# A change to a kernel

A Trainium2 kernel in raw Bass. Each change is traced through the code before it is run; then its result is given, and at the end why.

## The inputs

From the reference program:

~~~python
D_MODEL = 1024
BATCH = 1
SEQ = 1024
DEPTH = 1
DEC_BATCH = 8
DEC_SEQ = 8
PAST_LEN = 512
PAGE_SIZE = 128
D_MIX = D_MODEL
D_SSM = D_MIX // 2
D_ATTN = D_MIX - D_SSM
SSM_GROUP = 16
N_SSM_GROUPS = D_SSM // SSM_GROUP
SSM_STATE = 64
DT_MIN = 1e-3
DT_MAX = 1e-1
HEAD_DIM = 64
N_HEADS = D_ATTN // HEAD_DIM
D_IN = D_SSM + 3 * D_ATTN + N_HEADS
Q_BLOCK = 128
N_EXPERTS = 64
TOP_K = 6
N_EXPERT_GROUPS = 8
TOPK_GROUPS = 4
D_EXPERT = 256
D_SHARED = 256
ROUTED_SCALE = 2.5
MOE_BLOCK = 128
EPS = 1e-6
kernel_name = 'hymba_s5_fox_moe_adaln_step'
~~~

The reference program's inputs, by name, type and shape:

~~~text
x_prompt: float32 [1, 1024, 1024]
x_sample: float32 [8, 8, 1024]
c_prompt: float32 [1, 1024]
c_sample: float32 [8, 1024]
cache_k: float32 [1, 40, 128, 8, 64]
cache_v: float32 [1, 40, 128, 8, 64]
cache_logf: float32 [1, 40, 128, 8]
state_ssm_re: float32 [1, 8, 32, 64]
state_ssm_im: float32 [1, 8, 32, 64]
page_table: int32 [8, 4]
w_ada: float32 [1, 1024, 6144]
b_ada: float32 [1, 6144]
g_norm1: float32 [1, 1024]
w_in: float32 [1, 1024, 2056]
b_fgate: float32 [1, 8]
ssm_lambda_re: float32 [1, 32, 64]
ssm_lambda_im: float32 [1, 32, 64]
ssm_log_step: float32 [1, 32]
ssm_b_re: float32 [1, 32, 64, 16]
ssm_b_im: float32 [1, 32, 64, 16]
ssm_c_re: float32 [1, 32, 16, 64]
ssm_c_im: float32 [1, 32, 16, 64]
ssm_d: float32 [1, 32, 16]
w_glu: float32 [1, 512, 512]
b_glu: float32 [1, 512]
g_ssm_out: float32 [1, 512]
g_attn_out: float32 [1, 512]
w_out: float32 [1, 1024, 1024]
g_norm2: float32 [1, 1024]
w_router: float32 [1, 1024, 64]
router_bias: float32 [1, 64]
w_exp_gate: float32 [1, 64, 1024, 256]
w_exp_up: float32 [1, 64, 1024, 256]
w_exp_down: float32 [1, 64, 256, 1024]
w_sh_gate: float32 [1, 1024, 256]
w_sh_up: float32 [1, 1024, 256]
w_sh_down: float32 [1, 256, 1024]
g_final: float32 [1024]
w_ada_final: float32 [1024, 2048]
b_ada_final: float32 [2048]
~~~

## The kernel

This version passes the check below. Parts that the changes do not touch are left out, as marked.

~~~python
from contextlib import ExitStack
import numpy as np
import concourse.bass as bass
from concourse import mybir
ALU = mybir.AluOpType
ACT = mybir.ActivationFunctionType
F32 = mybir.dt.float32
BF16 = mybir.dt.bfloat16
I32 = mybir.dt.int32
AX = mybir.AxisListType
P = 128
D = 1024
KD = D // P
SEQ = 1024
# ... lines 15 to 17 left out
NS = NSEQ * CH
T = SEQ + NS
NT = 9
# ... lines 21 to 30 left out
PAST = PAGES * PAGE
E = 64
TOPK = 6
TOPG = 4
FE = 256
# ... lines 36 to 41 left out
NEG = -1e30
MAGIC = 12582912.0
# ... lines 44 to 49 stand in the diff
PI_SAFE = 3.1415925
# ... lines 51 to 56 stand in the diff
        self.count = [0] * len(filled)
        self.use = {}
    def fill(self, pe, key, s):
        if self.count[s]:
            pe.wait_ge(self.drained[s], self.count[s])
        self.count[s] += 1
        self.use[key] = (s, self.count[s])
    def full(self, ins, key):
        ins.then_inc(self.filled[self.use[key][0]], 1)
    def wait_full(self, eng, key):
        s, n = self.use[key]
        eng.wait_ge(self.filled[s], n)
    def empty(self, ins, key):
        ins.then_inc(self.drained[self.use[key][0]], 1)
    def wait_empty(self, eng, key):
        s, n = self.use[key]
        eng.wait_ge(self.drained[s], n)
def hymba_program(nc, ap, out):
    ctx = ExitStack()
    with ctx:
        def sem(name):
            return ctx.enter_context(nc.semaphore(name))
        arena_t = ctx.enter_context(nc.sbuf_tensor("arena", [P, 48928], F32))
# ... lines 80 to 86 stand in the diff
            if dt != F32:
                v = v.bitcast(dt)
            names = "abcd"[:len(shape)]
            if len(shape) > 1:
                v = v.rearrange(f"p ({' '.join(names)}) -> p {' '.join(names)}", **dict(zip(names[1:], shape[1:])))
            return v
        tail_at = [0]
        def small(*shape, dt=F32, parts=P):
            n = int(np.prod(shape))
            n4 = n if dt != BF16 else (n + 1) // 2
            at = tail_at[0]
# ... lines 98 to 106 left out
        slot = [psum[:, 0:2, :].rearrange("p a b -> p (a b)"), psum[:, 2:4, :].rearrange("p a b -> p (a b)")] + [psum[:, b, :] for b in range(4, 8)]
        slots = Slots([sem(f"slot_filled{i}") for i in range(6)], [sem(f"slot_drained{i}") for i in range(6)])
        ident = small(P)
        iota_row = small(P)
        iota_part = small(1)
        ones_col = small(1)
# ... lines 113 to 140 left out
        BS = arena(34336, GP, 2, 2, NST)
# ... lines 142 to 226 left out
        ring = arena(4096, RING, 3, KD * FE)
        x_rows = arena(0, 2, D)
        xTs = arena(2048, 2, KD, P)
        y_buf = arena(31776, 2, D)
# ... lines 231 to 238 left out
        rank = arena(36640, NT, E)
# ... lines 240 to 244 left out
        cnt = arena(38296, E)
        nblk = arena(38360, E)
        ends = arena(38424, E)
        below = arena(38488, E)
        r_bias = arena(38552, E)
        blk_expert = arena(38616, 1)
        blk_base = arena(38617, 1)
        blk_tmp = arena(38618, 1)
        pad_row = arena(38619, 1)
        denom = arena(38620, NT)
        n_pairs_t = arena(38629, 1, parts=1).bitcast(I32)
        slot_cols = arena(38716, 2, 5)
# ... lines 257 to 285 stand in the diff
        N_PACK = 45
        N_PHYS = ap["cache_k"].shape[1]
# ... lines 288 to 323 left out
        pool_step = sem("pool_step")
# ... lines 325 to 327 left out
        e_table = sem("e_table")
# ... lines 329 to 335 stand in the diff
        x_var = sem("x_var")
# ... lines 337 to 357 left out
        (ones_set, fg_exp, ss_root, smp_pool, gate_ready, rows_stored, o_done, o_sq, x1_ready, x1_sq, xn2_ready, rstd2_ready, h2_ready, scores_ready,
         sh_gu_out, sh_h, ys2_ready, routed, blocks_ready, table_ready, shared_stored, ld_rb, ld_shared, idx_mm, turned, gu_done,
         ht_turned, down_done, onehot_ready, idx_read, xt_copied, h_done, ht_copied, y_act, y_dve, scatter_done, idx_done, g_done,
         rank_step, slot_step, row_step, pool_tick, scattered, routed_done, rows_ready, x2_ready, x2_sq, y_out_ready, pad_scores, cols_ready) = (sem(n) for n in (
            "ones_set fg_exp ss_root smp_pool gate_ready rows_stored o_done o_sq x1_ready x1_sq xn2_ready rstd2_ready h2_ready scores_ready "
# ... lines 363 to 370 stand in the diff
        def dlink(ins):
            steps["dve"] += 1
            ins.then_inc(dve_step, 1)
            nc.vector.wait_ge(dve_step, steps["dve"])
# ... lines 375 to 378 left out
        def plink(ins):
            steps["pool"] += 1
            ins.then_inc(pool_step, 1)
            nc.gpsimd.wait_ge(pool_step, steps["pool"])
        def store(eng, dst, src, s=None, n=16):
            if s is None:
                n_stored[0] += 16
                eng.dma_start(dst, src).then_inc(stored, 16)
            else:
                eng.dma_start(dst, src).then_inc(s, 16)
# ... lines 389 to 396 left out
        def _(pe):
# ... lines 398 to 623 left out
            def turn_keys(b):
                pe.wait_ge(ld_page[b % 2], 16 * PAGES * (b // 2 + 1))
                for j in range(KA):
                    s_, at = ((1, 0), (1, PAST), (2, 0), (3, 0))[j]
# ... lines 628 to 736 left out
            def shared_down(t):
# ... lines 738 to 744 left out
                for n in range(2):
                    for k in range(2):
                        ins = pe.matmul(slot[t % 2][0:rows(t), n * 512:(n + 1) * 512], hTs[:, k, 0:rows(t)], sh_d[:, k, n * 512:(n + 1) * 512], start=(k == 0), stop=(k == 1))
                full(ins, ("YS2", t))
            for s_ in (idx_mm, turned, gu_done, ht_turned, down_done):
                pe.sem_inc(s_, 2)
# ... lines 751 to 765 stand in the diff
                            ins = pe.matmul(slot[0][:, i * E:(i + 1) * E], tri if j == i else ones_b, sel_b[:, j, :], start=(j == 0), stop=(j == i))
                    full(ins, "RK")
                    fill(pe, "CN", 5)
# ... lines 769 to 782 stand in the diff
            slots.wait_empty(pe, ("HS", 8))
# ... lines 784 to 786 left out
            n_pairs = pe.value_load(n_pairs_t[0:1, 0:1], min_val=1, max_val=MAXPAIR)
            def turn(b, par, gathers):
                pe.wait_ge(gathered[par], gathers * 16)
                pe.wait_ge(xt_copied, b + 1)
# ... lines 791 to 838 stand in the diff
                for smp in range(2):
                    fill(pe, ("FR", q, smp), smp)
                    for k in range(KD):
                        s_ = fin_s_cols[:, q, k, :] if smp else src[:, c + k, 0:1].to_broadcast([P, P])
                        ins = pe.transpose(slot[smp][0:NS if smp else P, k * P:(k + 1) * P], s_, ident)
                    full(ins, ("FR", q, smp))
        @block.vector
        def _(dve):
            full, empty = slots.wait_full, slots.empty
            tt, ts, stt, cp = dve.tensor_tensor, dve.tensor_scalar, dve.scalar_tensor_tensor, dve.tensor_copy
            def cmul(dr, di, ar, ai, br, bi, t, sign=1):
                dlink(tt(t, ai, bi, ALU.mult))
                dlink(tt(dr, ar, br, ALU.mult))
                dlink(tt(dr, dr, t, ALU.subtract))
# ... lines 853 to 855 left out
                    dlink(tt(di, di, t, ALU.add))
# ... lines 857 to 863 stand in the diff
            dlink(cp(prm, slot[0][:, 128:176]))
# ... lines 865 to 970 left out
            for q in range(8):
                full(dve, ("BS", q))
                dst = BS[:, 2 * q:2 * q + 2].rearrange("p g a r n -> p g r a n")
# ... lines 974 to 1007 left out
                    modulate(("X", t - 1), t - 1, slot[(t - 1) % 2], lambda k, t_=t - 1: tile_of(hT, t_, k), a1, lambda k: mod_t[:, k])
            modulate(("X", 8), 8, slot[0], lambda k: tile_of(hT, 8, k), a1, lambda k: mod_t[:, k])
# ... lines 1010 to 1015 left out
            for q in range(4):
                gs = slice(4 * q, 4 * q + 4)
# ... lines 1018 to 1201 left out
            dlink(ts(ssq, ssq, 1.0 / D, EPS, ALU.mult, ALU.add))
            dve.sem_inc(x_var, 1)
            dve.wait_ge(x_std, NT + 2)
            dlink(dve.reciprocal(rstd, rstd))
# ... lines 1206 to 1211 stand in the diff
            dlink(tt(biased, scores, r_bias.unsqueeze(1).to_broadcast([P, NT, E]), ALU.add))
            for t in range(NT):
# ... lines 1214 to 1241 left out
            dve.sem_inc(routed, 1)
# ... lines 1243 to 1258 left out
            empty(tt(rank, rk, sel_f, ALU.mult), "RK")
            slots.wait_empty(dve, "RK")
            dlink(ts(sel_f, sel_f, -1.0, None, ALU.add))
            dlink(tt(rank, rank, sel_f, ALU.add))
# ... lines 1263 to 1268 stand in the diff
            dlink(dve.tensor_tensor_scan(ends, ones_col.to_broadcast([P, E]), nblk, 0.0, ALU.mult, ALU.add))
            dlink(ts(below, ends, iota_part[:, 0:1], None, ALU.is_le))
            dlink(dve.tensor_reduce(blk_expert, below, AX.X, ALU.add))
            dlink(tt(below, below, nblk, ALU.mult))
# ... lines 1273 to 1316 stand in the diff
            loop_step = [0]
# ... lines 1318 to 1332 stand in the diff
                rlink(stt(slot_v[:, 1:2], slot_cols[:, par, 1:2], float(P), slot_cols[:, par, 0:1], ALU.mult, ALU.add), slot_step, i0 + 2)
# ... lines 1334 to 1342 stand in the diff
                by_f = lambda a: a.rearrange("r (p k) -> r p k", k=2)
                tt(h_row[:, par, :].rearrange("r (k p) -> r p k", k=2), by_f(e_g[:, par, :]), by_f(slot[2 + par][:, FE:2 * FE]), ALU.mult).then_inc(h_done, 1)
            def hidden_out(b):
                dve.wait_ge(ht_turned, b + 3)
                dve.wait_ge(down_done, b + 2)
                cp(hTs.rearrange("p k c -> p (k c)"), slot[4][:, 0:2 * P]).then_inc(ht_copied, 1)
# ... lines 1349 to 1353 left out
            slot_index(2, 0)
            rank_rows(3, 1)
            hidden(0, 0)
            hidden_out(0)
# ... lines 1358 to 1377 stand in the diff
            dve.wait_ge(rows_ready, 1)
# ... lines 1379 to 1385 stand in the diff
                    m = rows(t - 1)
                    dve.wait_ge(x2_sq, t)
                    ts(ssq[0:m, t - 1:t], ssq[0:m, t - 1:t], 1.0 / D, EPS, ALU.mult, ALU.add).then_inc(x_var, 1)
                if t >= 2:
                    i = t - 2
                    m, s_ = rows(i), int(i == 8)
                    dve.wait_ge(x_std, NT + 3 + i)
                    dlink(dve.reciprocal(rstd[0:m, i:i + 1], rstd[0:m, i:i + 1]))
                    stt(x1[0:m, i, :], x1[0:m, i, :], rstd[0:m, i:i + 1], fin_rows[0:m, 2 + s_, :], ALU.mult, ALU.mult).then_inc(y_scaled, 1)
        @block.scalar
        def _(act):
# ... lines 1397 to 1456 left out
            for q in range(8):
                for smp in range(2):
# ... lines 1459 to 1461 left out
                    dst = (y8 if smp else y)[:, :, groups_of(q)[0]:8 * (q // 2 + 1):2, :].rearrange("p t g i -> p g t i")
# ... lines 1463 to 1600 left out
            for t in range(NT):
# ... lines 1602 to 1606 left out
                f(sh_u[t % 2][0:m, :], slot[2 + t % 2][0:m, FE:2 * FE], ACT.Copy).then_inc(sh_gu_out, 1)
# ... lines 1608 to 1614 left out
                if t >= 2:
                    act.wait_ge(stored_ys[t % 2], 16 * (t // 2))
# ... lines 1617 to 1620 left out
            act.sem_inc(xt_copied, 1)
            act.sem_inc(y_act, 1)
            act.wait_ge(table_ready, 4)
            n_pairs = act.value_load(n_pairs_t[0:1, 0:1], min_val=1, max_val=MAXPAIR)
            def rows_turned(b, par):
                act.wait_ge(turned, b + 3)
                act.wait_ge(gu_done, b + 1)
                f(xTs[:, par].rearrange("p k c -> p (k c)"), slot[0], ACT.Copy).then_inc(xt_copied, 1)
            def gate(b, par):
                act.wait_ge(gu_done, b + 3)
                act.wait_ge(h_done, b + 1)
                f(e_g[:, par, :], slot[2 + par][:, 0:FE], ACT.Silu).then_inc(g_done, 1)
            rows_turned(0, 0)
# ... lines 1634 to 1649 stand in the diff
                    m = NS if smp else P
                    empty(f(fin_rows[0:m, 2 * q + smp, :], slot[smp][0:m, :], ACT.Copy), ("FR", q, smp))
# ... lines 1652 to 1664 left out
                    f(rstd[0:m, t - 1:t], ssq[0:m, t - 1:t], ACT.Sqrt).then_inc(x_std, 1)
# ... lines 1666 to 1672 stand in the diff
            pool.iota(iota_part, pattern=[[0, 1]], base=0, channel_multiplier=1, allow_small_or_imprecise_dtypes=True).then_inc(consts, 1)
            plink(pool.memset(ones_col, 1.0))
            plink(pool.memset(ones_b, 1.0))
            pool.affine_select(out=tri, in_=ones_b, compare_op=ALU.is_gt, fill=0.0, base=0, pattern=[[1, P]], channel_multiplier=-1).then_inc(consts, 1)
            plink(pool.memset(causal, 0.0))
            pool.affine_select(out=causal, in_=causal, compare_op=ALU.is_ge, fill=NEG, base=0, pattern=[[-1, P]], channel_multiplier=1).then_inc(consts, 1)
# ... lines 1679 to 1684 left out
            pool.tensor_copy(pack2[32:48, :].rearrange("g (a n) -> g a n", a=2), step_raw.unsqueeze(2).to_broadcast([GP, 2, NST])).then_inc(consts, 1)
# ... lines 1686 to 1717 left out
            pool.sem_inc(scatter_done, 2)
            pool.wait_ge(table_ready, 4)
            n_pairs = pool.value_load(n_pairs_t[0:1, 0:1], min_val=1, max_val=MAXPAIR)
            pool.wait_ge(rows_stored, 1)
            def gather(b, par):
                pool.wait_ge(idx_done, b + 1)
                pool.wait_ge(turned, b + 1)
                pool.sem_inc(pool_tick, 1)
                pool.indirect_dma_start(x_rows[:, par, :], None, h2_dram, bass.IndirectOffsetOnAxis(ap=g_idx[:, par:par + 1], axis=0)).then_inc(gathered[par], 16)
            gather(0, 0)
            gather(1, 1)
# ... lines 1729 to 1745 stand in the diff
                pool.wait_ge(y_scaled, t + 1)
                pool.tensor_tensor(x1[0:m, t, :], x1[0:m, t, :], fin_rows[0:m, 4 + s_, :], ALU.add).then_inc(y_out_ready, 1)
        @block.sync
        def _(sp):
            dma = sp.dma_start
            vec = lambda a, n: a.rearrange("l (c p) -> (l c) p", p=P) if n else a.rearrange("(c p) -> c p", p=P)
            dma(cond[0:1, :], ap["c_prompt"]).then_inc(ld["cond"], 16)
            dma(cond[1:NM, :], ap["c_sample"]).then_inc(ld["cond"], 16)
            def load_ada(n):
# ... lines 1755 to 1762 left out
                dma(ada_w[:, n % 2], src.rearrange("(k p) n -> p k n", p=P)[:, q * KPER:(q + 1) * KPER, :]).then_inc(ld_ada[n % 2], 16)
            load_ada(0)
            load_ada(1)
            at = 0
            for name, n in (("b_ada", 48), ("b_ada_final", 16), ("g_norm1", 8), ("g_norm2", 8), ("g_final", 8), ("b_glu", 4), ("g_ssm_out", 4), ("g_attn_out", 4)):
                dma(pack[at:at + n, :], vec(ap[name], name not in ("b_ada_final", "g_final"))).then_inc(ld["pack"], 16)
                at += n
            dma(pack2[0:16, :], ap["ssm_lambda_re"].rearrange("l (g a) n -> (l g) (a n)", a=2)).then_inc(ld["pack"], 16)
            dma(pack2[16:32, :], ap["ssm_lambda_im"].rearrange("l (g a) n -> (l g) (a n)", a=2)).then_inc(ld["pack"], 16)
            dma(step_raw, ap["ssm_log_step"].rearrange("l (g a) -> (l g) a", a=2)).then_inc(ld["step"], 16)
# ... lines 1773 to 1819 left out
            for t in range(NT):
                slots.wait_empty(sp, ("KT", t))
                dst = out["k_prompt"][0, 0].rearrange("t h d -> t (h d)")[t * P:(t + 1) * P] if t < 8 else out["k_sample"][0].rearrange("b s h d -> (b s) (h d)")
                store(sp, dst, k_tok[0:rows(t), t % 2, :], stored_k[t % 2])
                slots.wait_empty(sp, ("V", t))
                dst = out["v_prompt"][0, 0].rearrange("t h d -> t (h d)")[t * P:(t + 1) * P] if t < 8 else out["v_sample"][0].rearrange("b s h d -> (b s) (h d)")
# ... lines 1826 to 1844 left out
            for b in range(NSEQ):
# ... lines 1846 to 1853 left out
                dma(v_new[:, b % 2, :], v[b * CH:(b + 1) * CH, 8, :]).then_inc(ld_vnew[b % 2], 16)
                load_pages(b, vpg, "cache_v", ld_vpage)
                if 3 <= b < 7:
# ... lines 1857 to 1859 left out
                    dma(w_out[:, k0:k0 + 2, :], ap["w_out"][0].rearrange("(k p) n -> p k n", p=P)[:, k0:k0 + 2, :]).then_inc(ld["wout"], 16)
# ... lines 1861 to 1863 left out
            dma(w_router, ap["w_router"][0].rearrange("(k p) n -> p k n", p=P)).then_inc(ld["router"], 16)
            slots.wait_full(sp, "SR")
            dma(x1[:, 0:8, :], ap["x_prompt"][0].rearrange("(c t) d -> c t d", t=CH)).then_inc(ld_res, 16)
            dma(x1[0:NS, 8, :], ap["x_sample"].rearrange("b s d -> (b s) d")).then_inc(ld_res, 16)
            slots.wait_full(sp, ("OT", 8))
            slots.wait_full(sp, ("OT", 7))
            dma(sh_gu[:, :, 0:FE], ap["w_sh_gate"][0].rearrange("(k p) n -> p k n", p=P)).then_inc(ld_shared, 16)
            dma(sh_gu[:, :, FE:], ap["w_sh_up"][0].rearrange("(k p) n -> p k n", p=P)).then_inc(ld_shared, 16)
            dma(sh_d, ap["w_sh_down"][0].rearrange("(k p) n -> p k n", p=P)).then_inc(ld_shared, 16)
            slots.wait_full(sp, ("W", NT - 1, 1))
            dma(r_bias, ap["router_bias"].to_broadcast([P, E])).then_inc(ld_rb, 16)
            for t in range(NT):
                sp.wait_ge(h2_ready, t + 1)
                store(sp, h2_dram[t * P:t * P + rows(t), :], h2_row[0:rows(t), t % 2, :], stored_h2[t % 2])
# ... lines 1878 to 1921 stand in the diff
                store(sp, dst, x1[0:rows(t), t, :])
# ... lines 1923 to 1950 left out
~~~

## The check

Each version is built for the chip and then run in the instruction-level simulator with its race detector on. The run must end, and the outputs must be finite and agree with the reference within bounds. A version can fail by a data race, a semaphore race, a deadlock, NaN or inf, wrong values, a read of memory that it has not written, or a refusal by the build. The simulator fills memory that was never written with NaN and refuses most reads of bytes that still belong to an earlier tile.

## Change 1, to the kernel above

~~~diff
--- before.py
+++ after.py
@@ -44,6 +44,8 @@
 MAXPAIR = (T * TOPK // P + E + 1) // 2
 RING = 4
 MAXBLK = 128
+LANE = 32
+CAPS = (10, 9, 9, 8, 8, 7) + (6,) * 5 + (5,) * 11 + (4,) * 8 + (3,) * 16 + (2,) * 14 + (1,) * 4
 TWO_PI = 2.0 * np.pi
 C1 = 6.28125
 C2 = TWO_PI - C1
@@ -51,6 +53,41 @@
 IN_COLS = DA + 3 * DA + H
 def rows(t):
     return P if t < 8 else NS
+def sorted_rounds():
+    left = {m: [r for r in range(E) if CAPS[r] % 4 == m] for m in range(4)}
+    items = [[r] for r in left[0]]
+    while left[1] and left[3]:
+        items.append([left[3].pop(0), left[1].pop()] if CAPS[left[3][0]] > 4 else [left[1].pop(0), left[3].pop()])
+    for m in (1, 2):
+        while len(left[m]) > 1:
+            items.append([left[m].pop(0), left[m].pop()])
+    assert not (left[1] + left[2] + left[3]) and sum(CAPS) % 4 == 0
+    length = lambda it: -(-sum(CAPS[r] for r in it) // 4)
+    order, rounds, ahead = [], [], 0
+    while items:
+        it = min(items, key=lambda it: (abs(ahead + length(it) - len(it) - 1), len(it) if len(order) % 2 else -len(it), CAPS[it[0]]))
+        items.remove(it)
+        ahead += length(it) - len(it)
+        a, cap_a = len(order), CAPS[it[0]]
+        order += it
+        rounds += [[(0, 4, a, 4 * i)] for i in range(cap_a // 4)]
+        if len(it) == 2:
+            n, m = cap_a % 4, CAPS[it[1]] % 4
+            low, high = (n, a, cap_a - n), (m, a + 1, 0)
+            if n < m:
+                low, high = high, low
+            rounds.append([(0, low[0], *low[1:]), (low[0], n + m, *high[1:])])
+            rounds += [[(0, 4, a + 1, m + 4 * i)] for i in range(CAPS[it[1]] // 4)]
+    return order, rounds
+ORDER, ROUNDS = sorted_rounds()
+NR = len(ROUNDS)
+LAST_ROUND = [max(b for b, gs in enumerate(ROUNDS) if any(g[2] == k for g in gs)) for k in range(E)]
+assert NR % 2 == 0 and LAST_ROUND[E - RING] <= NR - 2
+def col_tiles(b):
+    gs = ROUNDS[b]
+    if len(gs) == 1 or gs[0][1] == 2 and gs[1][1] == 4:
+        return [g[:3] for g in gs]
+    return [(lane, lane + 1, g[2]) for g in gs for lane in range(g[0], g[1])]
 class Slots:
     def __init__(self, filled, drained):
         self.filled, self.drained = filled, drained
@@ -80,7 +117,7 @@
         tail_t = ctx.enter_context(nc.sbuf_tensor("tail", [P, 4280], F32))
         psum = ctx.enter_context(nc.psum_tensor("psum", [P, 8, 512], F32))
         h2_dram = nc.dram_tensor("h2_rows", (T, D), F32, kind="Internal").ap()
-        y_dram = nc.dram_tensor("moe_rows", (T + P, D), F32, kind="Internal").ap()
+        y_dram = nc.dram_tensor("moe_rows", (2 * (T + P), D), F32, kind="Internal").ap()
         def arena(at, *shape, dt=F32, parts=P):
             n = int(np.prod(shape))
             v = arena_t[0:parts, at:at + (n if dt != BF16 else (n + 1) // 2)]
@@ -257,29 +294,30 @@
         slot_v = arena(38636, 3)
         g_idx = arena(38644, 2).bitcast(I32)
         s_idx = arena(38646, 2).bitcast(I32)
-        blk_rank = arena(38648, 2, NT)
-        tok_cols = arena(38668, 2, NT, 5, dt=BF16)
+        blk_rank = arena(38832, 2, 2, NT)
+        tok_cols = arena(38736, 2, NT, 10, dt=BF16)
         onehot = arena(28672, 2, NT, P, dt=BF16)
         xb = x_buf.rearrange("p a b -> p (a b)")
         tok_all = xb[:, 0:1440].bitcast(BF16).rearrange("p (t e c) -> p t e c", t=NT, e=E)
         base_t = xb[:, 1440:1568]
         expert_i = xb[0:1, 1568:1696].bitcast(I32)
-        ring_i = arena(35488, MAXBLK, parts=1).bitcast(I32)
-        blk_ord = arena(38727, 1)
-        blk_ring = arena(38728, 1)
-        ord_expert = arena(38729, 1)
-        ord_release = arena(38730, 1)
-        filled_experts = arena(35744, E)
-        order_i = arena(35616, MAXBLK, parts=1).bitcast(I32)
-        ord_i = arena(35808, MAXBLK, parts=1).bitcast(I32)
-        release_i = arena(35936, MAXBLK, parts=1).bitcast(I32)
-        row_all = arena(36064, MAXBLK)
-        w_all = arena(36192, MAXBLK)
+        sorted_i = arena(35488, E, parts=1).bitcast(I32)
+        cap_row = arena(35552, E)
+        key_row = arena(35616, E)
+        key_col = arena(35680, 1)
+        rank_col = arena(35681, 1)
+        cap_col = arena(35682, 1)
+        rank_is = arena(35684, E, dt=BF16)
+        expert_id = arena(35716, P, dt=BF16)
+        row_off = arena(35780, 4)
+        row_all = arena(36064, NR + MAXBLK)
+        w_all = arena(36264, NR + MAXBLK)
         hTs = xb[:, 1696:1952].rearrange("p (k c) -> p k c", k=2)
         y_zero_src = arena(30720, D)
         y_zero = y_zero_src
         fin_rows = arena(21536, 6, D)
         y_rows = arena(4352, NT, D)
+        y_rows2 = [arena(13568 + D * t, D) if t < 5 else arena(27680 + D * (t - 5), D) for t in range(NT)]
         sq_junk2 = y_buf[:, 0, :]
         CHUNKS = [(0, 512), (512, 1024), (1024, T)]
         ATT = [(i, h) for h in range(H) for i in range(8)]
@@ -329,7 +367,6 @@
         s5_mats = sem("s5_mats")
         k_ready = sem("k_ready")
         cs_ready = sem("cs_ready")
-        cs_zero = sem("cs_zero")
         ada_used = sem("ada_used")
         mod_done = sem("mod_done")
         x_sq = sem("x_sq")
@@ -363,8 +400,8 @@
             "sh_gu_out sh_h ys2_ready routed blocks_ready table_ready shared_stored ld_rb ld_shared idx_mm turned gu_done "
             "ht_turned down_done onehot_ready idx_read xt_copied h_done ht_copied y_act y_dve scatter_done idx_done g_done "
             "rank_step slot_step row_step pool_tick scattered routed_done rows_ready x2_ready x2_sq y_out_ready pad_scores cols_ready").split())
-        ld_ring = [sem(f"ld_ring{i}") for i in range(RING)]
-        weights_in = sem("weights_in")
+        ld_gu = [sem(f"ld_gu{i}") for i in range(RING)]
+        ld_down = [sem(f"ld_down{i}") for i in range(RING)]
         gathered, stored_h2, stored_ys = ([sem(f"{n}{i}") for i in range(2)] for n in "gathered stored_h2 stored_ys".split())
         ld_y = [sem(f"ld_y{t}") for t in range(NT)]
         steps = {"dve": 0, "act": 0, "pool": 0}
@@ -751,15 +788,16 @@
             def index(b, par):
                 pe.wait_ge(onehot_ready, b + 1)
                 pe.wait_ge(idx_read, b + 1)
+                n = 10 if isinstance(b, int) and b < NR and len(ROUNDS[b]) == 2 else 5
                 for i in range(NT):
-                    ins = pe.matmul(slot[5][:, 0:5], onehot[:, par, i, :], tok_cols[:, par, i, :], start=(i == 0), stop=(i == NT - 1))
+                    ins = pe.matmul(slot[5][:, 0:n], onehot[:, par, i, :], tok_cols[:, par, i, 0:n], start=(i == 0), stop=(i == NT - 1))
                 ins.then_inc(idx_mm, 1)
             for t in range(1, NT):
                 if t > 1:
                     shared_gate_up(t)
                 shared_down(t - 1)
                 if t == 4:
-                    pe.wait_ge(routed, 1)
+                    pe.wait_ge(routed, 2)
                     fill(pe, "RK", 0)
                     for i in range(NT):
                         for j in range(i + 1):
@@ -769,14 +807,20 @@
                     for i in range(NT):
                         ins = pe.matmul(slot[5][:, 0:E], ones_b, sel_b[:, i, :], start=(i == 0), stop=(i == NT - 1))
                     full(ins, "CN")
-                if t == 6:
+                if t == 5:
                     pe.wait_ge(blocks_ready, 1)
+                    fill(pe, "PM", 5)
+                    pe.matmul(slot[5][:, 0:E], expert_id[0:E, :], rank_is[0:E, :], start=True, stop=True)
+                    ins = pe.transpose(slot[5][:, E:2 * E], cap_col[0:E, :].to_broadcast([E, P]), ident[0:E, 0:E])
+                    full(ins, "PM")
+                if t == 7:
+                    pe.wait_ge(blocks_ready, 2)
                     fill(pe, "BT", 1)
-                    for i, col in enumerate((blk_base, blk_expert, blk_ord, blk_ring, ord_expert, ord_release)):
+                    for i, col in enumerate((blk_base, blk_expert)):
                         ins = pe.transpose(slot[1][:, i * P:(i + 1) * P], col.to_broadcast([P, P]), ident)
                     full(ins, "BT")
             slots.wait_empty(pe, "BT")
-            slots.wait_empty(pe, "CN")
+            slots.wait_empty(pe, "PM")
             index(0, 0)
             index(1, 1)
             shared_down(NT - 1)
@@ -791,48 +835,58 @@
                 for k in range(KD):
                     ins = pe.transpose(slot[0][:, k * P:(k + 1) * P], x_rows[:, par, k * P:(k + 1) * P], ident)
                 ins.then_inc(turned, 1)
-            def place(b):
-                n = pe.value_load(ord_i[0:1, bass.ds(b, 1)], min_val=0, max_val=E - 1)
-                at = bass.ds(pe.value_load(ring_i[0:1, bass.ds(b, 1)], min_val=0, max_val=RING - 1), 1)
-                pe.wait_ge(weights_in, n + 1)
-                return at
-            def gate_up(b, par, at):
+            def weights_of(b, par, pair, s_, n):
+                if isinstance(b, int) and b < NR:
+                    for k in sorted({g[2] for g in ROUNDS[b]}):
+                        pe.wait_ge(s_[k % RING], n * (k // RING + 1))
+                    return [(lo * LANE, hi * LANE, RING - 1 - k % RING) for lo, hi, k in col_tiles(b)]
+                pe.wait_ge(s_[par], pair * n + n * (E // RING + 1))
+                return [(0, P, RING - 1 - par)]
+            def gate_up(b, par, pair=0):
                 pe.wait_ge(xt_copied, b + 2)
                 pe.wait_ge(h_done, b + 1)
+                tiles = weights_of(b, par, pair, ld_gu, 32)
                 for k in range(KD):
-                    gu = ring[:, at, 0:2, k * FE:(k + 1) * FE].rearrange("p a u n -> p (a u) n")
-                    ins = pe.matmul(slot[2 + par].rearrange("p (u n) -> p u n", u=2), xTs[:, par, k, :], gu, start=(k == 0), stop=(k == KD - 1))
+                    for lo, hi, at in tiles:
+                        gu = ring[:, at, 0:2, k * FE:(k + 1) * FE]
+                        ins = pe.matmul(slot[2 + par][lo:hi, :].rearrange("p (u n) -> p u n", u=2), xTs[:, par, k, lo:hi], gu, start=(k == 0), stop=(k == KD - 1))
                 ins.then_inc(gu_done, 1)
+            def down(b, par, pair=0):
+                pe.wait_ge(ht_copied, b + 2)
+                pe.wait_ge(y_act, b + 1)
+                pe.wait_ge(y_dve, b + 1)
+                tiles = weights_of(b, par, pair, ld_down, 16)
+                for n in range(2):
+                    for k in range(2):
+                        for lo, hi, at in tiles:
+                            ins = pe.matmul(slot[1][lo:hi, n * 512:(n + 1) * 512], hTs[:, k, lo:hi], ring[:, at, 2, k * D + n * 512:k * D + (n + 1) * 512], start=(k == 0), stop=(k == 1))
+                ins.then_inc(down_done, 1)
             def turn_h(b, par):
                 pe.wait_ge(h_done, b + 3)
                 pe.wait_ge(ht_copied, b + 1)
                 for k in range(2):
                     ins = pe.transpose(slot[4][:, k * P:(k + 1) * P], h_row[:, par, k * P:(k + 1) * P], ident)
                 ins.then_inc(ht_turned, 1)
+            def round_(b, par, gathers, pair=0, next_pair=0):
+                gate_up(b + 1, 1 - par, next_pair)
+                turn(b + 2, par, gathers)
+                down(b, par, pair)
+                turn_h(b + 1, 1 - par)
+                index(b + 4, par)
             turn(0, 0, 1)
             index(2, 0)
-            gate_up(0, 0, place(0))
+            gate_up(0, 0)
             turn(1, 1, 1)
             turn_h(0, 0)
             index(3, 1)
+            for b in range(NR):
+                round_(b, b % 2, b // 2 + 2)
             with pe.Fori(0, n_pairs) as j:
                 for par in range(2):
-                    b = j * 2 + par
-                    at = bass.ds(pe.value_load(ring_i[0:1, bass.ds(b, 1)], min_val=0, max_val=RING - 1), 1)
-                    gate_up(b + 1, 1 - par, place(b + 1))
-                    turn(b + 2, par, j + 2)
-                    pe.wait_ge(ht_copied, b + 2)
-                    pe.wait_ge(y_act, b + 1)
-                    pe.wait_ge(y_dve, b + 1)
-                    for n in range(2):
-                        for k in range(2):
-                            ins = pe.matmul(slot[1][:, n * 512:(n + 1) * 512], hTs[:, k, :], ring[:, at, 2, k * D + n * 512:k * D + (n + 1) * 512].rearrange("p a n -> p (a n)"), start=(k == 0), stop=(k == 1))
-                    ins.then_inc(down_done, 1)
-                    turn_h(b + 1, 1 - par)
-                    index(b + 4, par)
-            pe.wait_ge(y_act, n_pairs * 2 + 1)
-            pe.wait_ge(y_dve, n_pairs * 2 + 1)
-            pe.wait_ge(xt_copied, n_pairs * 2 + 3)
+                    round_(j * 2 + (NR + par), par, j + (NR // 2 + 2), j, j + par)
+            pe.wait_ge(y_act, n_pairs * 2 + (NR + 1))
+            pe.wait_ge(y_dve, n_pairs * 2 + (NR + 1))
+            pe.wait_ge(xt_copied, n_pairs * 2 + (NR + 3))
             pe.sem_inc(down_done, 2)
             pe.wait_ge(cols_ready, 1)
             for q, (c, src) in enumerate(((40, mod_t), (0, af), (48, mod_t))):
@@ -857,7 +911,7 @@
                 else:
                     dlink(stt(di, di, -1.0, t, ALU.mult, ALU.subtract))
             full(dve, "CS")
-            dve.wait_ge(cs_zero, 1)
+            dve.wait_ge(pool_step, 1)
             empty(cp(cs_t[:, :, 0:NM], slot[5][:, 0:KD * NM].rearrange("p (k m) -> p k m", k=KD)), "CS")
             full(dve, "T0")
             dlink(cp(pack_t, slot[0][:, 0:100]))
@@ -1206,6 +1260,8 @@
             dve.sem_inc(rstd2_ready, 1)
             for t in range(NT):
                 modulate(("X2", t), t, slot[0], lambda k, t_=t: h2T[:, k, t_ * P:t_ * P + rows(t_)], a2, lambda k: mod_t[:, 24 + k])
+            dlink(dve.memset(y_zero_src, 0.0))
+            dve.sem_inc(routed, 1)
             dve.wait_ge(scores_ready, 1)
             dve.wait_ge(ld_rb, 16)
             dve.wait_ge(pad_scores, 1)
@@ -1263,6 +1319,23 @@
             full(dve, "CN")
             empty(cp(cnt, slot[5][:, 0:E]), "CN")
             slots.wait_empty(dve, "CN")
+            dlink(stt(key_row, cnt, 64.0, iota_row[:, 0:E], ALU.mult, ALU.subtract))
+            dlink(tt(below[0:E, :], key_row[0:E, :], ident[0:E, 0:E], ALU.mult))
+            dlink(dve.tensor_reduce(key_col[0:E, :], below[0:E, :], AX.X, ALU.add))
+            dlink(ts(below[0:E, :], key_row[0:E, :], key_col[0:E, 0:1], None, ALU.is_gt))
+            dlink(dve.tensor_reduce(rank_col[0:E, :], below[0:E, :], AX.X, ALU.add))
+            cp(expert_id[0:E, :], iota_part[0:E, :].to_broadcast([E, P]))
+            ts(rank_is[0:E, :], iota_row[0:E, 0:E], rank_col[0:E, 0:1], None, ALU.is_equal)
+            dlink(dve.memset(cap_col[0:E, :], 1.0))
+            for c in range(2, CAPS[0] + 1):
+                dlink(stt(cap_col[0:E, :], rank_col[0:E, :], float(sum(cap >= c for cap in CAPS)), cap_col[0:E, :], ALU.is_lt, ALU.add))
+            dve.sem_inc(blocks_ready, 1)
+            full(dve, "PM")
+            dlink(cp(sorted_i, slot[5][0:1, 0:E]))
+            empty(cp(cap_row, slot[5][:, E:2 * E]), "PM")
+            slots.wait_empty(dve, "PM")
+            dve.sem_inc(table_ready, 1)
+            dlink(stt(cnt, cap_row, -float(LANE), cnt, ALU.mult, ALU.add))
             dlink(ts(nblk, cnt, 0.0, None, ALU.is_gt))
             for i in range(1, NT):
                 dlink(stt(nblk, cnt, float(P * i), nblk, ALU.is_gt, ALU.add))
@@ -1273,44 +1346,26 @@
             dlink(dve.tensor_reduce(blk_base, below, AX.X, ALU.add))
             dlink(tt(blk_base, iota_part, blk_base, ALU.subtract))
             dlink(ts(blk_base, blk_base, float(P), None, ALU.mult))
+            dlink(ts(blk_expert, blk_expert, float(E - 1), None, ALU.min))
+            dlink(ts(below, iota_row[:, 0:E], blk_expert[:, 0:1], None, ALU.is_equal))
+            dlink(tt(below, below, cap_row, ALU.mult))
+            dlink(dve.tensor_reduce(blk_tmp, below, AX.X, ALU.add))
+            dlink(stt(blk_base, blk_tmp, float(LANE), blk_base, ALU.mult, ALU.add))
             dlink(ts(blk_tmp, iota_part, ends[:, E - 1:E], 65536.0, ALU.is_ge, ALU.mult))
             dlink(tt(blk_base, blk_base, blk_tmp, ALU.add))
-            dlink(ts(blk_expert, blk_expert, float(E - 1), None, ALU.min))
-            dlink(ts(filled_experts, nblk, 0.0, None, ALU.is_gt))
-            dlink(ts(below, ends, iota_part[:, 0:1], None, ALU.is_le))
-            dlink(tt(below, below, filled_experts, ALU.mult))
-            dlink(dve.tensor_reduce(blk_ord, below, AX.X, ALU.add))
-            dlink(dve.tensor_reduce(blk_tmp, filled_experts, AX.X, ALU.add))
-            dlink(ts(blk_tmp, blk_tmp, -1.0, None, ALU.add))
-            dlink(tt(blk_ord, blk_ord, blk_tmp, ALU.min))
-            dlink(ts(blk_ring, blk_ord, -0.5 * (RING - 1), 1.0 / RING, ALU.add, ALU.mult))
-            dlink(ts(blk_ring, blk_ring, MAGIC, -MAGIC, ALU.add, ALU.add))
-            dlink(stt(blk_ring, blk_ring, float(RING), blk_ord, ALU.mult, ALU.subtract))
-            dlink(ts(blk_ring, blk_ring, float(RING - 1), None, ALU.add))
-            dlink(dve.tensor_tensor_scan(cnt, ones_col.to_broadcast([P, E]), filled_experts, 0.0, ALU.mult, ALU.add))
-            dlink(ts(below, cnt, iota_part[:, 0:1], None, ALU.is_le))
-            dlink(dve.tensor_reduce(ord_expert, below, AX.X, ALU.add))
-            dlink(ts(ord_expert, ord_expert, float(E - 1), None, ALU.min))
-            dlink(ts(blk_tmp, iota_part, float(1 - RING), None, ALU.add))
-            dlink(ts(below, cnt, blk_tmp[:, 0:1], None, ALU.is_le))
-            dlink(tt(below, below, nblk, ALU.mult))
-            dlink(dve.tensor_reduce(ord_release, below, AX.X, ALU.add))
-            dlink(ts(blk_tmp, ord_release, ends[:, E - 1:E], 2.0, ALU.is_equal, ALU.mult))
-            dlink(ts(ord_release, ord_release, 2.0, None, ALU.add))
-            dlink(tt(ord_release, ord_release, blk_tmp, ALU.add))
             dlink(ts(blk_tmp, ends[:, E - 1:E], 0.5, 0.25, ALU.mult, ALU.add))
             dlink(ts(blk_tmp, blk_tmp, MAGIC, -MAGIC, ALU.add, ALU.add))
+            dlink(ts(blk_tmp, blk_tmp, 1.0, None, ALU.max))
             dlink(cp(n_pairs_t, blk_tmp[0:1, :]))
             dve.sem_inc(blocks_ready, 1)
             full(dve, "BT")
             dlink(cp(base_t, slot[1][:, 0:P]))
-            for i, row in enumerate((expert_i, ord_i, ring_i, order_i, release_i)):
-                ins = cp(row, slot[1][0:1, (i + 1) * P:(i + 2) * P])
-            empty(ins, "BT")
+            empty(cp(expert_i, slot[1][0:1, P:2 * P]), "BT")
             slots.wait_empty(dve, "BT")
+            for lane in range(4):
+                dlink(ts(row_off[:, lane:lane + 1], iota_part, float(LANE * lane) if lane else 1e9, float(T + P), ALU.is_ge, ALU.mult))
             dlink(ts(pad_row, iota_part, float(T), None, ALU.add))
-            dlink(dve.memset(y_zero_src, 0.0))
-            dve.sem_inc(table_ready, 4)
+            dve.sem_inc(table_ready, 3)
             for s_, n in ((idx_read, 1), (h_done, 2), (ht_copied, 1), (y_dve, 1)):
                 dve.sem_inc(s_, n)
             n_pairs = dve.value_load(n_pairs_t[0:1, 0:1], min_val=1, max_val=MAXPAIR)
@@ -1318,15 +1373,31 @@
             def rlink(ins, s_, val):
                 ins.then_inc(s_, 1)
                 dve.wait_ge(s_, val)
-            def rank_rows(b, par):
-                e = dve.value_load(expert_i[0:1, bass.ds(b, 1)], min_val=0, max_val=E - 1)
+            groups_before = [sum(len(gs) for gs in ROUNDS[:b]) for b in range(NR + 1)]
+            def rank_rows(b, par, blk=None):
+                if blk is None:
+                    dve.wait_ge(idx_mm, b + 1)
+                    for g, (lo, hi, k, unit) in enumerate(ROUNDS[b]):
+                        e = dve.value_load(sorted_i[0:1, ORDER[k]:ORDER[k] + 1], min_val=0, max_val=E - 1)
+                        ts(blk_rank[:, par, g], rank[:, :, bass.ds(e, 1)].rearrange("p t e -> p (t e)"), float(LANE * (lo - unit)), None, ALU.add).then_inc(rank_step, 1)
+                        cp(tok_cols[:, par, :, 5 * g:5 * g + 5], tok_all[:, :, bass.ds(e, 1), :].rearrange("p t a c -> p t (a c)"))
+                    dve.wait_ge(rank_step, groups_before[b + 1])
+                    for g, (lo, hi, k, unit) in enumerate(ROUNDS[b]):
+                        w = (hi - lo) * LANE
+                        ins = tt(onehot[:, par, :, lo * LANE:hi * LANE], iota_row[:, lo * LANE:hi * LANE].unsqueeze(1).to_broadcast([P, NT, w]), blk_rank[:, par, g].unsqueeze(2).to_broadcast([P, NT, w]), ALU.is_equal)
+                    ins.then_inc(onehot_ready, 1)
+                    return
+                e = dve.value_load(expert_i[0:1, bass.ds(blk, 1)], min_val=0, max_val=E - 1)
                 dve.wait_ge(idx_mm, b + 1)
-                rlink(ts(blk_rank[:, par], rank[:, :, bass.ds(e, 1)].rearrange("p t e -> p (t e)"), base_t[:, bass.ds(b, 1)], None, ALU.subtract), rank_step, b + 1)
-                cp(tok_cols[:, par], tok_all[:, :, bass.ds(e, 1), :].rearrange("p t a c -> p t (a c)"))
-                tt(onehot[:, par], iota_row.unsqueeze(1).to_broadcast([P, NT, P]), blk_rank[:, par].unsqueeze(2).to_broadcast([P, NT, P]), ALU.is_equal).then_inc(onehot_ready, 1)
+                rlink(ts(blk_rank[:, par, 0], rank[:, :, bass.ds(e, 1)].rearrange("p t e -> p (t e)"), base_t[:, bass.ds(blk, 1)], None, ALU.subtract), rank_step, blk + (groups_before[NR] + 1))
+                cp(tok_cols[:, par, :, 0:5], tok_all[:, :, bass.ds(e, 1), :].rearrange("p t a c -> p t (a c)"))
+                tt(onehot[:, par], iota_row.unsqueeze(1).to_broadcast([P, NT, P]), blk_rank[:, par, 0].unsqueeze(2).to_broadcast([P, NT, P]), ALU.is_equal).then_inc(onehot_ready, 1)
             def slot_index(b, par):
                 dve.wait_ge(idx_mm, b + 3)
-                rlink(cp(slot_cols[:, par], slot[5][:, 0:5]), idx_read, b + 2)
+                gs = ROUNDS[b] if isinstance(b, int) and b < NR else [(0, 4, 0, 0)]
+                for g, (lo, hi, k, unit) in enumerate(gs):
+                    ins = cp(slot_cols[lo * LANE:hi * LANE, par], slot[5][lo * LANE:hi * LANE, 5 * g:5 * g + 5])
+                rlink(ins, idx_read, b + 2)
                 dve.wait_ge(turned, b + 1)
                 i0 = b * 5
                 rlink(ts(slot_v[:, 0:1], slot_cols[:, par, 0:1], 1.0, None, ALU.min), slot_step, i0 + 1)
@@ -1334,9 +1405,10 @@
                 rlink(tt(slot_v[:, 1:2], slot_v[:, 1:2], slot_v[:, 0:1], ALU.subtract), slot_step, i0 + 3)
                 cp(g_idx[:, par:par + 1], slot_v[:, 1:2])
                 rlink(ts(slot_v[:, 0:1], slot_v[:, 0:1], -1.0, 1.0, ALU.mult, ALU.add), slot_step, i0 + 4)
-                stt(row_all[:, bass.ds(b, 1)], slot_v[:, 0:1], pad_row[:, 0:1], slot_v[:, 1:2], ALU.mult, ALU.add)
+                at = slice(b, b + 1) if isinstance(b, int) else bass.ds(b, 1)
+                stt(row_all[:, at], slot_v[:, 0:1], pad_row[:, 0:1], slot_v[:, 1:2], ALU.mult, ALU.add)
                 rlink(tt(slot_v[:, 2:3], slot_cols[:, par, 2:3], slot_cols[:, par, 3:4], ALU.add), slot_step, i0 + 5)
-                tt(w_all[:, bass.ds(b, 1)], slot_v[:, 2:3], slot_cols[:, par, 4:5], ALU.add).then_inc(idx_done, 1)
+                tt(w_all[:, at], slot_v[:, 2:3], slot_cols[:, par, 4:5], ALU.add).then_inc(idx_done, 1)
             def hidden(b, par):
                 dve.wait_ge(g_done, b + 1)
                 dve.wait_ge(ht_turned, b + 1)
@@ -1358,20 +1430,24 @@
             slot_index(3, 1)
             rank_rows(4, 0)
             dve.wait_ge(shared_stored, 1)
+            def round_(b, par, ahead=None):
+                at = slice(b, b + 1) if isinstance(b, int) else bass.ds(b, 1)
+                mixed = ROUNDS[b][0][1] % 4 if isinstance(b, int) and b < NR else 0
+                hidden(b + 1, 1 - par)
+                rank_rows(b + 5, 1 - par, ahead)
+                dve.wait_ge(scatter_done, b + 1)
+                rlink(ts(s_idx[:, par:par + 1], row_all[:, at], row_off[:, mixed:mixed + 1], None, ALU.add), row_step, b + 1)
+                dve.wait_ge(down_done, b + 3)
+                ts(y_buf[:, par, 512:D], slot[1][:, 512:D], w_all[:, at], None, ALU.mult).then_inc(y_dve, 1)
+                hidden_out(b + 1)
+                dve.wait_ge(y_act, b + 2)
+                slot_index(b + 4, par)
+            for b in range(NR):
+                round_(b, b % 2, b + 5 - NR if b + 5 >= NR else None)
             with dve.Fori(0, n_pairs) as j:
                 for par in range(2):
-                    b = j * 2 + par
-                    hidden(b + 1, 1 - par)
-                    rank_rows(b + 5, 1 - par)
-                    dve.wait_ge(scatter_done, b + 1)
-                    rlink(cp(s_idx[:, par:par + 1], row_all[:, bass.ds(b, 1)]), row_step, b + 1)
-                    dve.wait_ge(down_done, b + 3)
-                    ts(y_buf[:, par, 512:D], slot[1][:, 512:D], w_all[:, bass.ds(b, 1)], None, ALU.mult).then_inc(y_dve, 1)
-                    hidden_out(b + 1)
-                    dve.wait_ge(y_act, b + 2)
-                    slot_index(b + 4, par)
-            dve.wait_ge(down_done, n_pairs * 2 + 2)
-            dve.wait_ge(weights_in, E)
+                    round_(j * 2 + (NR + par), par, j * 2 + (par + 5))
+            dve.wait_ge(down_done, n_pairs * 2 + (NR + 2))
             for q, src in enumerate((mod_t[:, 40:48, 1:NM], af[:, :, 1:NM], mod_t[:, 48:56, 1:NM])):
                 dlink(cp(fin_s_cols[:, q].rearrange("p k (b s) -> p k b s", b=NSEQ), src.unsqueeze(3).to_broadcast([P, KD, NSEQ, CH])))
             dve.sem_inc(cols_ready, 1)
@@ -1379,7 +1455,8 @@
             for t in range(NT + 2):
                 if t < NT:
                     m, s_ = rows(t), int(t == 8)
-                    dve.wait_ge(ld_y[t], 16)
+                    dve.wait_ge(ld_y[t], 32)
+                    dlink(tt(y_rows[0:m, t, :], y_rows[0:m, t, :], y_rows2[t][0:m, :], ALU.add))
                     dlink(tt(y_rows[0:m, t, :], y_rows[0:m, t, :], fin_rows[0:m, s_, :], ALU.mult))
                     tt(x1[0:m, t, :], x1[0:m, t, :], y_rows[0:m, t, :], ALU.add).then_inc(x2_ready, 1)
                 if 1 <= t <= NT:
@@ -1634,16 +1711,19 @@
             gate(0, 0)
             rows_turned(1, 1)
             act.wait_ge(shared_stored, 1)
+            def round_(b, par):
+                at = slice(b, b + 1) if isinstance(b, int) else bass.ds(b, 1)
+                gate(b + 1, 1 - par)
+                rows_turned(b + 2, par)
+                act.wait_ge(down_done, b + 3)
+                act.wait_ge(scatter_done, b + 1)
+                act.wait_ge(idx_done, b + 1)
+                f(y_buf[:, par, 0:512], slot[1][:, 0:512], ACT.Copy, scale=w_all[:, at]).then_inc(y_act, 1)
+            for b in range(NR):
+                round_(b, b % 2)
             with act.Fori(0, n_pairs) as j:
                 for par in range(2):
-                    b = j * 2 + par
-                    gate(b + 1, 1 - par)
-                    rows_turned(b + 2, par)
-                    act.wait_ge(down_done, b + 3)
-                    act.wait_ge(scatter_done, b + 1)
-                    act.wait_ge(idx_done, b + 1)
-                    f(y_buf[:, par, 0:512], slot[1][:, 0:512], ACT.Copy, scale=w_all[:, bass.ds(b, 1)]).then_inc(y_act, 1)
-            act.wait_ge(weights_in, E)
+                    round_(j * 2 + (NR + par), par)
             for q in range(3):
                 for smp in range(2):
                     full(act, ("FR", q, smp))
@@ -1666,7 +1746,6 @@
         @block.gpsimd
         def _(pool):
             plink(pool.memset(cs_t, 0.0))
-            pool.sem_inc(cs_zero, 1)
             plink(pool.memset(ident, 0.0))
             pool.affine_select(out=ident, in_=ident, compare_op=ALU.not_equal, fill=1.0, base=0, pattern=[[-1, P]], channel_multiplier=1).then_inc(consts, 1)
             pool.iota(iota_row, pattern=[[1, P]], base=0, channel_multiplier=0, allow_small_or_imprecise_dtypes=True).then_inc(consts, 1)
@@ -1729,17 +1808,20 @@
             gather(2, 0)
             gather(3, 1)
             pool.wait_ge(shared_stored, 1)
+            def round_(b, par):
+                pool.wait_ge(y_act, b + 2)
+                pool.wait_ge(y_dve, b + 2)
+                pool.sem_inc(pool_tick, 1)
+                pool.indirect_dma_start(y_dram, bass.IndirectOffsetOnAxis(ap=s_idx[:, par:par + 1], axis=0), y_buf[:, par, :], None,
+                                        compute_op=ALU.add).then_inc(scattered, 16)
+                gather(b + 4, par)
+                pool.wait_ge(scattered, (b + 1) * 16)
+                pool.sem_inc(scatter_done, 1)
+            for b in range(NR):
+                round_(b, b % 2)
             with pool.Fori(0, n_pairs) as j:
                 for par in range(2):
-                    b = j * 2 + par
-                    pool.wait_ge(y_act, b + 2)
-                    pool.wait_ge(y_dve, b + 2)
-                    pool.sem_inc(pool_tick, 1)
-                    pool.indirect_dma_start(y_dram, bass.IndirectOffsetOnAxis(ap=s_idx[:, par:par + 1], axis=0), y_buf[:, par, :], None,
-                                            compute_op=ALU.add).then_inc(scattered, 16)
-                    gather(b + 4, par)
-                    pool.wait_ge(scattered, (b + 1) * 16)
-                    pool.sem_inc(scatter_done, 1)
+                    round_(j * 2 + (NR + par), par)
             pool.sem_inc(routed_done, 1)
             for t in range(NT):
                 m, s_ = rows(t), int(t == 8)
@@ -1878,44 +1960,49 @@
             sp.wait_ge(stored_h2[0], 80)
             sp.wait_ge(stored_h2[1], 64)
             sp.sem_inc(rows_stored, 1)
+            sp.wait_ge(routed, 1)
+            dma(y_dram[T:, :].rearrange("(a p) d -> p a d", p=E), y_zero[0:E, :].unsqueeze(1).to_broadcast([E, (T + 2 * P) // E, D])).then_inc(stored_h2[1], 16)
             for t in range(NT - 1):
                 sp.wait_ge(ys2_ready, t + 1)
                 store(sp, y_dram[t * P:t * P + rows(t), :], y_buf[0:rows(t), t % 2, :], stored_ys[t % 2])
             eg = ap["w_exp_gate"][0].rearrange("e (p k) n -> e p (k n)", p=P)
             eu = ap["w_exp_up"][0].rearrange("e (p k) n -> e p (k n)", p=P)
             ed = ap["w_exp_down"][0].rearrange("e (p k) n -> e p (k n)", p=P)
-            def load_expert(n, q):
-                release = sp.value_load(release_i[0:1, bass.ds(n, 1)], min_val=2, max_val=MAXBLK)
-                e = sp.value_load(order_i[0:1, bass.ds(n, 1)], min_val=0, max_val=E - 1)
+            def load_expert(e, q):
                 dst = ring[:, RING - 1 - q]
-                sp.wait_ge(down_done, release)
                 for i, w_e in enumerate((eg, eu, ed)):
-                    dma(dst[:, i, :], w_e[bass.ds(e, 1)].rearrange("a p n -> (a p) n")).then_inc(ld_ring[q], 16)
-            sp.wait_ge(table_ready, 4)
+                    dma(dst[:, i, :], w_e[bass.ds(e, 1)].rearrange("a p n -> (a p) n")).then_inc(ld_gu[q] if i < 2 else ld_down[q], 16)
+            def load_sorted(k):
+                e = sp.value_load(sorted_i[0:1, ORDER[k]:ORDER[k] + 1], min_val=0, max_val=E - 1)
+                if k >= RING:
+                    sp.wait_ge(down_done, 2 + LAST_ROUND[k - RING] + 1)
+                load_expert(e, k % RING)
+            sp.wait_ge(table_ready, 1)
             slots.wait_full(sp, ("W", NT - 1, 1))
-            load_expert(0, 0)
+            load_sorted(0)
             t = NT - 1
             sp.wait_ge(ys2_ready, NT)
             store(sp, y_dram[t * P:t * P + rows(t), :], y_buf[0:rows(t), t % 2, :], stored_ys[t % 2])
-            dma(y_dram[T:, :], y_zero).then_inc(stored_ys[1], 16)
+            for k in range(1, RING):
+                load_sorted(k)
             sp.wait_ge(stored_ys[0], 80)
-            sp.wait_ge(stored_ys[1], 80)
+            sp.wait_ge(stored_ys[1], 64)
+            sp.wait_ge(stored_h2[1], 80)
             sp.sem_inc(shared_stored, 1)
-            sp.wait_ge(ld_ring[0], 48)
-            sp.sem_inc(weights_in, 1)
-            with sp.Fori(0, E // RING - 1) as j:
-                for i in range(RING):
-                    q = (i + 1) % RING
-                    load_expert(j * RING + (i + 1), q)
-                    sp.wait_ge(ld_ring[q], (j + 1) * 48 if q else (j + 2) * 48)
-                    sp.sem_inc(weights_in, 1)
-            for q in range(1, RING):
-                load_expert(E - RING + q, q)
-                sp.wait_ge(ld_ring[q], 48 * (E // RING))
-                sp.sem_inc(weights_in, 1)
+            for k in range(RING, E):
+                load_sorted(k)
+            sp.wait_ge(table_ready, 4)
+            n_pairs = sp.value_load(n_pairs_t[0:1, 0:1], min_val=1, max_val=MAXPAIR)
+            with sp.Fori(0, n_pairs) as j:
+                for q in range(2):
+                    e = sp.value_load(expert_i[0:1, bass.ds(j * 2 + q, 1)], min_val=0, max_val=E - 1)
+                    sp.wait_ge(down_done, j * 2 + (NR + q + 1))
+                    load_expert(e, q)
+            sp.sem_inc(ld_gu[0], 32)
             sp.wait_ge(routed_done, 1)
             for t in range(NT):
                 dma(y_rows[0:rows(t), t, :], y_dram[t * P:t * P + rows(t), :]).then_inc(ld_y[t], 16)
+                dma(y_rows2[t][0:rows(t), :], y_dram[T + P + t * P:T + P + t * P + rows(t), :]).then_inc(ld_y[t], 16)
             for t in range(NT):
                 sp.wait_ge(y_out_ready, t + 1)
                 dst = out["y_prompt"][0].rearrange("(c t) d -> t c d", t=CH)[t] if t < 8 else out["y_sample"].rearrange("b s d -> (b s) d")
~~~

### Trace

1. Hunks in order.
 - CAPS, LANE and `sorted_rounds` form a static schedule; `col_tiles` gives 32-column lanes.
 - `y_dram` doubles. `tok_cols`, `blk_rank`, `row_all`, `w_all` move or grow; `sorted_i`, `cap_row`, `key_*`, `rank_is`, `expert_id`, `row_off`, `y_rows2` are new.
 - `cs_zero`, `ld_ring`, `weights_in` go; `ld_gu`, `ld_down` come.
 - PE: `index` takes 5 or 10 columns, PM uses bank of slot 5, BT moves to t==7, rounds are static then dynamic.
 - DVE: ranking, `y_zero` memset earlier, `rank_rows`, `slot_index`, `round_`. ACT and Pool: same split.
 - SP: zero fill, sorted loads, overflow loads, second y load.

2. Do the asserts hold? CAPS has 6+5+11+8+16+14+4 = 64 entries and sums to 51+30+55+32+48+28+4 = 248, a multiple of 4. By residue: mod 0 has 10, mod 1 has 17, mod 2 has 20, mod 3 has 17. The 17 one/three pairs and 10 two/two pairs use all of them with no waste, so NR = 62, even. A round holds at most two experts, so expert 60 cannot be in the last round; the second assert holds.

3. Pair (9,3): n=1, m=3, swapped, giving `(0,3,a+1,0)` and `(3,4,a,8)`. Pair (7,1): `(0,3,a,4)`, `(3,4,a+1,0)`. Pair (10,2): `(0,2,a,8)`, `(2,4,a+1,0)`. Every lane is covered, and the first group always has two or three lanes.

4. Ranking. `key_row` = 64·cnt − e is distinct; `key_col` is its diagonal; `rank_col` counts larger keys. PM gives sum over e of e·(n == rank[e]), the expert at rank n; integers up to 63 are exact in bf16. `cap_col` starts at 1 and adds (rank < count of caps ≥ c) for c = 2..10, which is CAPS[rank]. The unlinked `cp(expert_id...)` and `ts(rank_is...)` precede linked DVE ops on a strict FIFO, before `dve.sem_inc(blocks_ready, 1)`. PM's matmul is complete before its transpose clears bits, not data, in bank 7. The later BT wait asks `blocks_ready` 2, the second increment.

5. Does PE at t==5 deadlock with DVE? DVE passes CN, increments `blocks_ready`, then waits PM. `fill(pe, "PM", 5)` needs CN drained, which DVE has done. BT at t==7 uses slot 1 after ("YS2", 5) drains; `shared_down(7)` at t=8 waits for BT's drain, done by DVE alone. `table_ready` becomes 1, then 4. No cycle in printed lines.

6. One-hot. `blk_rank` = rank + 32(lo − unit), compared with iota in [32lo, 32hi): matches rank 32·unit onward. An unselected −1 becomes 32(lo−unit)−1, below 32lo, so never matches. `rank_step` is waited to `groups_before[b+1]`; dynamic block blk waits groups_before[62]+blk+1. Blocks: static b=57 passes ahead=0, b=61 passes 4, dynamic j=0 par=0 passes 5: contiguous.

7. `index` reads 10 columns only for two-group rounds, where `rank_rows` wrote both halves. `slot_index` copies 5g..5g+5 for each group's partitions, starting at 0, 64 or 96. No unwritten column is read.

8. Column tiles. Widths 32, 64 or 128 start at multiples of their width, outputs lie in separate quadrants of a bank. The Trainium skill's PSUM page says `first_mm` clears only the quadrants written, so interleaved accumulation across lanes keeps each partial sum. `gu_done` on the last matmul covers all, as matmuls complete in program order.

9. Weight semaphores. Load k waits `down_done` ≥ LAST_ROUND[k−4]+3, that is, down of that round (initial value 2, round b gives b+3). Could expert k be needed too early? `gate_up(F)` runs before `down(F−1)`, so LAST ≤ F−2 is needed. Between k−4 and k lie three experts, at most two per round, so F ≥ LAST+2. No hang.
 Overflow j=0: q=0 waits 63, round 60 down; q=1 waits 64, round 61. `gate_up(62)` asks `ld_gu[0]` ≥ 32·17 = 544 after sixteen static loads gave 512, plus 32. Middle j: 32j+544, matching. Waits are on full totals of both DMAs, and refill follows the consumer.

10. Can `sp.sem_inc(ld_gu[0], 32)` satisfy a real load's wait early? The last q=1 load waits `down_done` ≥ 62+2n, round 62+2n−3's down, issued after `gate_up(62+2n−2)` that had waited for the last q=0 weights. So the extra 32 meets only the dummy `gate_up(62+2n)`, which reads old finite weights. Closed.

11. Scatter duplicates. One token may choose both experts of a mixed round; the DMA page says repeated indices lose additions. `row_off[:, mixed]` sends the second group's partitions T+P rows on, and pad rows T+p stay distinct. Zeroing covers rows T to 2432: 1344 = 64·21 rows. `stored_h2[1]` goes 64 to 80, awaited before `shared_stored`; `stored_ys` totals are 80 and 64. `row_off` lane 0 is zero by the 1e9 threshold.

12. Bounds. MAXPAIR = 58: highest `row_all` column is 62+115+4 = 181 < 190; `expert_i` index at most 120 < 128. `blk_base` adds 32·cap of the block's expert; `n_pairs` is at least 1.

13. `y_rows2[5]` (27680–28704) overlaps ring slot 3, and [5]–[7] overlap `onehot` (28672–29824). SP writes after `routed_done`. Pool's last `gather(b+4)` waits `idx_done` b+5, from `slot_index(b+4)`, which waits `idx_mm` b+7, so PE's last index is complete; DVE's last one-hot write precedes that too. The dummy `gate_up` precedes `down(b)`, which the scatter needed. Ordered.

14. Removed `weights_in` waits before `fin_rows` (21536–27680): every load is consumed by a round waiting on `ld_gu` and `ld_down`, and FR is later on PE. DVE waits `down_done` 2n+64, the last round's value. PE's final counts: y_act 1+62+2n, xt_copied 3+62+2n; both match. `pool_step` ≥ 1 can only be the first memset, the only plink before it.

15. `y_zero` memset now runs before scoring at 30720–31744; other owners of those bytes then, and of 36320–36454 and 38736–38868, stand in left-out lines. No printed line conflicts. `sorted_i` unrolls many `value_load`s; the limit on registers is not shown.

16. Weighing: nothing printed yields a fault. The riskiest access is the second y load over `onehot` and ring, closed by `pool.wait_ge(idx_done, b + 1)` in `gather`. Remaining risk is hidden aliasing, chiefly the moved memset. Forecast: the version should pass.

Verdict before the run: it passes the check (chance of passing: 77 in 100).

### Result

The version passed the check. It also gave the right result on a Trainium2 chip.

## Why change 1 passed

A near version was refused by the build:

~~~text
AssertionError: TensorCopy input 0 (psum) accesses 96 partitions starting at partition 32; an SBUF/PSUM operand of a non-DMA instruction must start at partition 0 (up to 128 partitions), 64 (up to 64) or 32 or 96 (up to 32)
  line 2031, in kernel: hymba_program(nc, ap, out)
  line 896, in hymba_program: @block.vector
  line 1423, in _: slot_index(2, 0)
  line 1396, in slot_index: ins = cp(slot_cols[lo * LANE:hi * LANE, par], slot[5][lo * LANE:hi * LANE, 5 * g:5 * g + 5])
~~~

From that version to this one:

~~~diff
--- before.py
+++ after.py
@@ -46,5 +46,5 @@
 MAXBLK = 128
 LANE = 32
-CAPS = (10, 9, 9, 8, 8, 7) + (6,) * 5 + (5,) * 11 + (4,) * 8 + (3,) * 15 + (2,) * 14 + (1,) * 5
+CAPS = (10, 9, 9, 8, 8, 7) + (6,) * 5 + (5,) * 11 + (4,) * 8 + (3,) * 16 + (2,) * 14 + (1,) * 4
 TWO_PI = 2.0 * np.pi
 C1 = 6.28125
@@ -62,5 +62,5 @@
         while len(left[m]) > 1:
             items.append([left[m].pop(0), left[m].pop()])
-    assert not (left[1] + left[2] + left[3])
+    assert not (left[1] + left[2] + left[3]) and sum(CAPS) % 4 == 0
     length = lambda it: -(-sum(CAPS[r] for r in it) // 4)
     order, rounds, ahead = [], [], 0
@@ -74,5 +74,8 @@
         if len(it) == 2:
             n, m = cap_a % 4, CAPS[it[1]] % 4
-            rounds.append([(0, n, a, cap_a - n), (n, n + m, a + 1, 0)])
+            low, high = (n, a, cap_a - n), (m, a + 1, 0)
+            if n < m:
+                low, high = high, low
+            rounds.append([(0, low[0], *low[1:]), (low[0], n + m, *high[1:])])
             rounds += [[(0, 4, a + 1, m + 4 * i)] for i in range(CAPS[it[1]] // 4)]
     return order, rounds
@@ -1430,5 +1433,5 @@
             def round_(b, par, ahead=None):
                 at = slice(b, b + 1) if isinstance(b, int) else bass.ds(b, 1)
-                mixed = ROUNDS[b][0][1] % 4 if isinstance(b, int) else 0
+                mixed = ROUNDS[b][0][1] % 4 if isinstance(b, int) and b < NR else 0
                 hidden(b + 1, 1 - par)
                 rank_rows(b + 5, 1 - par, ahead)
@@ -1959,5 +1962,5 @@
             sp.sem_inc(rows_stored, 1)
             sp.wait_ge(routed, 1)
-            dma(y_dram[T:, :].rearrange("(a p) d -> p a d", p=E), y_zero[0:E, :].unsqueeze(1).to_broadcast([E, (T + 2 * P) // E, D])).then_inc(stored_ys[1], 16)
+            dma(y_dram[T:, :].rearrange("(a p) d -> p a d", p=E), y_zero[0:E, :].unsqueeze(1).to_broadcast([E, (T + 2 * P) // E, D])).then_inc(stored_h2[1], 16)
             for t in range(NT - 1):
                 sp.wait_ge(ys2_ready, t + 1)
@@ -1984,5 +1987,6 @@
                 load_sorted(k)
             sp.wait_ge(stored_ys[0], 80)
-            sp.wait_ge(stored_ys[1], 80)
+            sp.wait_ge(stored_ys[1], 64)
+            sp.wait_ge(stored_h2[1], 80)
             sp.sem_inc(shared_stored, 1)
             for k in range(RING, E):
~~~

The place most likely to break is the per-group copy in `slot_index`, `cp(slot_cols[lo * LANE:hi * LANE, par], slot[5][lo * LANE:hi * LANE, 5 * g:5 * g + 5])`. It makes the schedule's lane bounds into partition bounds of a VectorE operand.

The rule is given by the build message, not by the skill pages. A non-DMA operand may start at partition 0 (up to 128 partitions), at 64 (up to 64), or at 32 or 96 (up to 32).

The near version emitted `(0, n, a, cap_a - n), (n, n + m, a + 1, 0)`. With n = 1 and m = 3 the second group is `(1, 4, a + 1, 0)`, lanes 1 to 3, so the copy covers partitions 32 to 127. That is the message's 96 partitions starting at 32, met in `slot_index(2, 0)`.

In this version, `if n < m:` followed by `low, high = high, low` puts the larger group first. The possible splits become 0–95 with 96–127, and 0–63 with 64–127, all legal. The matmul outputs obey the same limits, because `col_tiles` cuts a 3+1 round into single lanes.

The other differing lines do not bear on this message, and their separate effect was not run. The pass on the chip is shown by the result.

The trace in hindsight. Step 3 decided it: the pair (9,3) is swapped to `(0,3,a+1,0)` and `(3,4,a,8)`. Step 7 then has the copies "starting at 0, 64 or 96". Neither step states the limit on partitions per start, so the bounds were recorded without being tested for legality.

Step 16 named the second y load as the riskiest access instead.



Step 15 rested on left-out lines for the moved memset and the regrown buffers, and left the register limit open. The build, the simulator run and the chip run settle these doubts for the tested inputs.

To carry over. When a change splits an engine operand by lanes of 32 partitions, list every start and length the schedule can produce and test each against the build's limits: 0 up to 128, 64 up to 64, 32 or 96 up to 32.
